# Attention of the first layer: a third transposed-probability buffer and deferred value matmuls for the windowed pairs

A Trainium2 kernel in raw Bass, reviewed for correctness before it was run.

## The reference

~~~python
import math
import jax
import jax.numpy as jnp
from jax import lax
import numpy as np
D_MODEL = 1024
BATCH = 1
SEQ = 1024
DEPTH = 2
CHUNK = 64
HEAD_DIM = 64
A_Q_HEADS = 8
A_KV_HEADS = 2
A_WINDOW = 128
A_WINDOW_CHUNKS = A_WINDOW // CHUNK
B_HEADS = 8
SB_BLOCK = 128
C_HEADS = 16
C_LEFT_CHUNKS = 8
C_REL_CLIP = 256
C_REL_SIZE = (CHUNK - 1) + C_REL_CLIP + 1
T5_BUCKETS = 32
T5_MAX_DIST = 128
N_GROUPS = 4
EXPERTS_PER_GROUP = 8
N_EXPERTS = N_GROUPS * EXPERTS_PER_GROUP
D_EXPERT = 512
MOE_TOP_K = 2
MOE_BLOCK = 128
DEEPNORM_ALPHA = (2 * DEPTH) ** 0.25
DEEPNORM_BETA = (8 * DEPTH) ** -0.25
LN_EPS = 1e-5
NEG_INF = -1e30
N_EVEN = (DEPTH + 1) // 2
N_ODD = DEPTH // 2
A_Q_W = A_Q_HEADS * HEAD_DIM
A_KV_W = A_KV_HEADS * HEAD_DIM
B_W = B_HEADS * HEAD_DIM
AB_SPLIT_SIZES = (A_Q_W, A_KV_W, A_KV_W, B_W, B_W, B_W)
AB_IN = sum(AB_SPLIT_SIZES)
AB_OUT = A_Q_W + B_W
C_W = C_HEADS * HEAD_DIM
kernel_name = "hybrid_swa_stickbreak_chunkattn_hmoe"
def layer_norm(x, g, b):
    xf = x.astype(jnp.float32)
    mu = jnp.mean(xf, axis=-1, keepdims=True)
    var = jnp.mean(jnp.square(xf - mu), axis=-1, keepdims=True)
    y = (xf - mu) * lax.rsqrt(var + LN_EPS) * g.astype(jnp.float32) + b.astype(jnp.float32)
    return y.astype(x.dtype)
def t5_bucket(rel):
    nb = T5_BUCKETS // 2
    max_exact = nb // 2
    ret = jnp.where(rel > 0, nb, 0)
    n = jnp.abs(rel)
    nf = jnp.maximum(n, 1).astype(jnp.float32)
    large = max_exact + (jnp.log(nf / max_exact) / math.log(T5_MAX_DIST / max_exact)
                         * (nb - max_exact)).astype(jnp.int32)
    large = jnp.minimum(large, nb - 1)
    return ret + jnp.where(n < max_exact, n, large)
def swa_sink_attention(q, k, v, sinks, t5_bias):
    b, s = q.shape[0], q.shape[1]
    nc = s // CHUNK
    grp = A_Q_HEADS // A_KV_HEADS
    band = A_WINDOW_CHUNKS * CHUNK
    qc = q.reshape(b, nc, CHUNK, A_KV_HEADS, grp, HEAD_DIM)
    def band_of(t):
        tc = t.reshape(b, nc, CHUNK, A_KV_HEADS, HEAD_DIM)
        parts = [jnp.pad(tc, ((0, 0), (n, 0), (0, 0), (0, 0), (0, 0)))[:, :nc]
                 for n in range(A_WINDOW_CHUNKS - 1, -1, -1)]
        return jnp.concatenate(parts, axis=2)
    kb, vb = band_of(k), band_of(v)
    scores = jnp.einsum('bcqkgd,bcskd->bckgqs', qc, kb).astype(jnp.float32) * HEAD_DIM ** -0.5
    qi = jnp.arange(CHUNK)
    kj = jnp.arange(band)
    rel = (kj[None, :] - (band - CHUNK)) - qi[:, None]
    bias = t5_bias[t5_bucket(rel)].astype(jnp.float32)
    bias = jnp.transpose(bias, (2, 0, 1)).reshape(A_KV_HEADS, grp, CHUNK, band)
    key_pos = jnp.arange(nc)[:, None] * CHUNK - (band - CHUNK) + kj[None, :]
    valid = (key_pos >= 0)[None, :, None, None, None, :]
    scores = jnp.where(valid, scores + bias, NEG_INF)
    sink = sinks.astype(jnp.float32).reshape(A_KV_HEADS, grp)[None, None, :, :, None, None]
    m = jnp.maximum(jnp.max(scores, axis=-1, keepdims=True), sink)
    p = jnp.exp(scores - m)
    probs = p / (jnp.sum(p, axis=-1, keepdims=True) + jnp.exp(sink - m))
    out = jnp.einsum('bckgqs,bcskd->bcqkgd', probs.astype(vb.dtype), vb)
    return out.reshape(b, s, A_Q_W)
def stick_breaking_attention(q, k, v):
    b, s = q.shape[0], q.shape[1]
    nblk = s // SB_BLOCK
    scale = HEAD_DIM ** -0.5
    qh = jnp.transpose(q, (0, 2, 1, 3)).astype(jnp.float32)
    kh = jnp.transpose(k, (0, 2, 1, 3)).astype(jnp.float32)
    vh = jnp.transpose(v, (0, 2, 1, 3))
    q_blocks = jnp.transpose(qh.reshape(b, B_HEADS, nblk, SB_BLOCK, HEAD_DIM), (2, 0, 1, 3, 4))
    key_pos = jnp.arange(s)
    def one_block(args):
        qb, i = args
        z = jnp.einsum('bhqd,bhsd->bhqs', qb, kh) * scale
        qpos = i * SB_BLOCK + jnp.arange(SB_BLOCK)
        causal = (key_pos[None, :] < qpos[:, None])[None, None]
        log_keep = jnp.where(causal, jax.nn.log_sigmoid(-z), 0.0)
        later = lax.cumsum(log_keep, axis=3, reverse=True) - log_keep
        w = jnp.where(causal, jnp.exp(jax.nn.log_sigmoid(z) + later), 0.0)
        return jnp.einsum('bhqs,bhsd->bhqd', w.astype(vh.dtype), vh)
    out = lax.map(one_block, (q_blocks, jnp.arange(nblk)))
    return jnp.transpose(out, (1, 0, 3, 2, 4)).reshape(b, s, B_W)
def chunk_band_attention(q, k, v, rel_table):
    b, s = q.shape[0], q.shape[1]
    nc = s // CHUNK
    left = C_LEFT_CHUNKS * CHUNK
    band = left + CHUNK
    kp = jnp.pad(k, ((0, 0), (left, 0), (0, 0), (0, 0)))
    vp = jnp.pad(v, ((0, 0), (left, 0), (0, 0), (0, 0)))
    qi = jnp.arange(CHUNK)
    kj = jnp.arange(band)
    dist = qi[:, None] + left - kj[None, :]
    idx = jnp.clip(dist, -(CHUNK - 1), C_REL_CLIP) + (CHUNK - 1)
    bias = rel_table[:, idx].astype(jnp.float32)
    scale = HEAD_DIM ** -0.5
    def one_chunk(c):
        start = c * CHUNK
        qc = lax.dynamic_slice_in_dim(q, start, CHUNK, axis=1)
        kc = lax.dynamic_slice_in_dim(kp, start, band, axis=1)
        vc = lax.dynamic_slice_in_dim(vp, start, band, axis=1)
        sc = jnp.einsum('bqhd,bshd->bhqs', qc, kc).astype(jnp.float32) * scale + bias
        valid = (start - left + kj) >= 0
        sc = jnp.where(valid[None, None, None, :], sc, NEG_INF)
        p = jax.nn.softmax(sc, axis=-1)
        return jnp.einsum('bhqs,bshd->bqhd', p.astype(vc.dtype), vc)
    out = lax.map(one_chunk, jnp.arange(nc))
    return jnp.transpose(out, (1, 0, 2, 3, 4)).reshape(b, s, C_W)
def ab_mixer(x, w_in, w_out, sinks, t5_bias):
    b, s, _ = x.shape
    proj = x @ w_in
    splits = list(np.cumsum(AB_SPLIT_SIZES)[:-1])
    qa, ka, va, qb, kb, vb = jnp.split(proj, splits, axis=-1)
    ya = swa_sink_attention(qa.reshape(b, s, A_Q_HEADS, HEAD_DIM),
                            ka.reshape(b, s, A_KV_HEADS, HEAD_DIM),
                            va.reshape(b, s, A_KV_HEADS, HEAD_DIM), sinks, t5_bias)
    yb = stick_breaking_attention(qb.reshape(b, s, B_HEADS, HEAD_DIM),
                                  kb.reshape(b, s, B_HEADS, HEAD_DIM),
                                  vb.reshape(b, s, B_HEADS, HEAD_DIM))
    return jnp.concatenate([ya, yb], axis=-1) @ w_out
def c_mixer(x, w_in, w_out, rel_table):
    b, s, _ = x.shape
    q, k, v = jnp.split(x @ w_in, 3, axis=-1)
    y = chunk_band_attention(q.reshape(b, s, C_HEADS, HEAD_DIM),
                             k.reshape(b, s, C_HEADS, HEAD_DIM),
                             v.reshape(b, s, C_HEADS, HEAD_DIM), rel_table)
    return y @ w_out
def hier_moe(x, w_group, b_group, w_router, b_router, w_gate, w_up, w_down):
    b, s, d = x.shape
    n = b * s
    xt = x.reshape(n, d)
    g_logits = (xt @ w_group).astype(jnp.float32) + b_group.astype(jnp.float32)
    g_prob = jax.nn.softmax(g_logits, axis=-1)
    g_sel = jnp.argmax(g_logits, axis=-1)
    g_gate = jnp.take_along_axis(g_prob, g_sel[:, None], axis=1)
    e_logits = jnp.einsum('nd,gde->nge', xt, w_router).astype(jnp.float32) + b_router.astype(jnp.float32)
    e_logits = jnp.take_along_axis(e_logits, g_sel[:, None, None], axis=1)[:, 0]
    top_val, top_idx = lax.top_k(e_logits, MOE_TOP_K)
    weights = g_gate * jax.nn.softmax(top_val, axis=-1)
    expert_ids = g_sel[:, None] * EXPERTS_PER_GROUP + top_idx
    n_pairs = n * MOE_TOP_K
    tok = jnp.repeat(jnp.arange(n, dtype=jnp.int32), MOE_TOP_K)
    eid = expert_ids.reshape(-1).astype(jnp.int32)
    wt = weights.reshape(-1)
    order = jnp.argsort(eid)
    se = eid[order]
    counts = jnp.bincount(eid, length=N_EXPERTS)
    padded = ((counts + MOE_BLOCK - 1) // MOE_BLOCK) * MOE_BLOCK
    starts = jnp.cumsum(counts) - counts
    pends = jnp.cumsum(padded)
    pstarts = pends - padded
    dest = pstarts[se] + (jnp.arange(n_pairs) - starts[se])
    n_rows = n_pairs + N_EXPERTS * MOE_BLOCK
    n_blocks = n_rows // MOE_BLOCK
    row_tok = jnp.full((n_rows,), n, dtype=jnp.int32).at[dest].set(tok[order])
    row_w = jnp.zeros((n_rows,), jnp.float32).at[dest].set(wt[order])
    block_e = jnp.minimum(jnp.searchsorted(pends, jnp.arange(n_blocks) * MOE_BLOCK, side='right'),
                          N_EXPERTS - 1)
    x_pad = jnp.concatenate([xt, jnp.zeros((1, d), xt.dtype)], axis=0)
    xr = x_pad[row_tok].reshape(n_blocks, MOE_BLOCK, d)
    def expert_block(args):
        xb, e = args
        h = jax.nn.silu(xb @ w_gate[e]) * (xb @ w_up[e])
        return h @ w_down[e]
    out = lax.map(expert_block, (xr, block_e)).reshape(n_rows, d)
    y = jax.ops.segment_sum(out * row_w[:, None], row_tok, num_segments=n + 1)[:n]
    return y.astype(x.dtype).reshape(b, s, d)
def setup_inputs(seed: int = 0) -> dict:
    key = jax.random.key(seed)
    ks = jax.random.split(key, 18)
    f32 = jnp.float32
    nrm = lambda k, shape, sc: jax.random.normal(k, shape, f32) * sc
    return {
        "x": nrm(ks[0], (BATCH, SEQ, D_MODEL), 1.0),
        "ab_w_in": nrm(ks[1], (N_EVEN, D_MODEL, AB_IN), D_MODEL ** -0.5),
        "ab_w_out": nrm(ks[2], (N_EVEN, AB_OUT, D_MODEL), AB_OUT ** -0.5 * DEEPNORM_BETA),
        "ab_sinks": nrm(ks[3], (N_EVEN, A_Q_HEADS), 0.5),
        "t5_bias": nrm(ks[4], (T5_BUCKETS, A_Q_HEADS), 0.5),
        "c_w_in": nrm(ks[5], (N_ODD, D_MODEL, 3 * C_W), D_MODEL ** -0.5),
        "c_w_out": nrm(ks[6], (N_ODD, C_W, D_MODEL), C_W ** -0.5 * DEEPNORM_BETA),
        "c_rel_bias": nrm(ks[7], (N_ODD, C_HEADS, C_REL_SIZE), 0.5),
        "ln_gain": 1.0 + nrm(ks[8], (DEPTH, 2, D_MODEL), 0.02),
        "ln_bias": nrm(ks[9], (DEPTH, 2, D_MODEL), 0.02),
        "moe_w_group": nrm(ks[10], (DEPTH, D_MODEL, N_GROUPS), D_MODEL ** -0.5),
        "moe_b_group": nrm(ks[11], (DEPTH, N_GROUPS), 0.01),
        "moe_w_router": nrm(ks[12], (DEPTH, N_GROUPS, D_MODEL, EXPERTS_PER_GROUP), D_MODEL ** -0.5),
        "moe_b_router": nrm(ks[13], (DEPTH, N_GROUPS, EXPERTS_PER_GROUP), 0.01),
        "moe_w_gate": nrm(ks[14], (DEPTH, N_EXPERTS, D_MODEL, D_EXPERT), D_MODEL ** -0.5),
        "moe_w_up": nrm(ks[15], (DEPTH, N_EXPERTS, D_MODEL, D_EXPERT), D_MODEL ** -0.5),
        "moe_w_down": nrm(ks[16], (DEPTH, N_EXPERTS, D_EXPERT, D_MODEL), D_EXPERT ** -0.5 * DEEPNORM_BETA),
    }
def reference(x, ab_w_in, ab_w_out, ab_sinks, t5_bias, c_w_in, c_w_out, c_rel_bias,
              ln_gain, ln_bias, moe_w_group, moe_b_group, moe_w_router, moe_b_router,
              moe_w_gate, moe_w_up, moe_w_down):
    for layer in range(DEPTH):
        j = layer // 2
        if layer % 2 == 0:
            mix = ab_mixer(x, ab_w_in[j], ab_w_out[j], ab_sinks[j], t5_bias)
        else:
            mix = c_mixer(x, c_w_in[j], c_w_out[j], c_rel_bias[j])
        x = layer_norm(DEEPNORM_ALPHA * x + mix, ln_gain[layer, 0], ln_bias[layer, 0])
        ffn = hier_moe(x, moe_w_group[layer], moe_b_group[layer], moe_w_router[layer],
                       moe_b_router[layer], moe_w_gate[layer], moe_w_up[layer], moe_w_down[layer])
        x = layer_norm(DEEPNORM_ALPHA * x + ffn, ln_gain[layer, 1], ln_bias[layer, 1])
    return x
_drawn_inputs = setup_inputs
def setup_inputs(seed=0):
    import zlib
    import numpy as np
    out = dict(_drawn_inputs(seed))
    spreads = {}
    factors = {'ab_sinks': 25.416,
     'c_rel_bias': 2.957,
     'moe_b_group': 17.033,
     'moe_b_router': 7.258,
     't5_bias': 2.956}
    for name, (base, spread) in spreads.items():
        noise = np.random.default_rng([zlib.crc32(name.encode()), seed]).standard_normal(out[name].shape)
        drawn = base * np.exp(spread * noise) if base else spread * noise
        out[name] = jnp.asarray(drawn.astype(out[name].dtype))
    for name, factor in factors.items():
        out[name] = (out[name] * factor).astype(out[name].dtype)
    return out
~~~

## The kernel before

This version passed the check below.

Parts that the change does not touch are left out, as marked.

~~~python
import math
from contextlib import ExitStack
import numpy as np
import concourse.bass as bass
import concourse.mybir as mybir
F32 = mybir.dt.float32
F32R = mybir.dt.float32r
BF16 = mybir.dt.bfloat16
I32 = mybir.dt.int32
ALU = mybir.AluOpType
ACT = mybir.ActivationFunctionType
AX = mybir.AxisListType
P = 128
SEQ = 1024
D = 1024
TILES = SEQ // P
CH = D // P
DH = 64
BANK = 512
CHUNK = 64
ALPHA = 4 ** 0.25
LN_EPS = 1e-5
NEG = -1e30
GROUPS, PER_GROUP = 4, 8
EXPERTS = GROUPS * PER_GROUP
FF = 512
FCH = FF // P
PAIRS = 2 * SEQ
EXTRA = PAIRS // P - 1
BLOCKS = EXPERTS + EXTRA
NO_ROW = 4 * PAIRS
LINE_A, LINE_C = 384, 768
SLOT_W = 4096
KB = 256
AT_X_HI, AT_X_LO, AT_ROWS, AT_WORK = 0, 32, 64, 96
AT_GATE = 185
AT_ROUTE, AT_CHOICE, AT_PICKS = 172.25, 201, 168.25
EARLY, MADE = 2, 1
FILL = 14
ARENA_KB = 202.75
ROUTE_GROUPS = ((0, 1, 2), (3, 4, 5), (6,), (7,))
ENTRY = [2 * group[0] for group in ROUTE_GROUPS]
ENTRIES = 2 * TILES
Q, K, V = "q", "k", "v"
FIRST, EXTRAS = 1, 2
EXPS, MARKS = 1, 2
COUNTS, MARKED = 1, 2
WEIGHTS, PLAN = 1, 2
# ... lines 49 to 65 left out
class Layer:
    def __init__(self, pairs, first, fills):
        self.pairs = pairs
        self.steps = TILES * len(pairs)
        self.jobs = [Job(m, pairs[n]) for m, n in first]
        self.first = len(first)
        self.fills = []
        for f in fills:
            self.fills.append(list(range(len(self.jobs), len(self.jobs) + len(f))))
            self.jobs += [Job(m, pairs[n]) for m, n in f]
        self.index = {(j.m, j.pair.n): i for i, j in enumerate(self.jobs)}
        self.slot = [i if i < 3 else 0 for i in range(len(self.jobs))]
        first = range(self.first)
        halves = [(i, g) for g in range(2) for i in first]
        halves += [(i, g) for i in range(self.first, len(self.jobs)) for g in range(2)]
        self.nth = {half: n for n, half in enumerate(halves)}
        self.nth_split = {}
        for i, g in halves:
            if self.jobs[i].m != V:
                self.nth_split[i, g] = len(self.nth_split)
        self.landed = []
        so_far = [0, 0, 0]
        for i, j in enumerate(self.jobs):
            so_far[self.slot[i]] += 16 * len(j.cols)
            self.landed.append(so_far[self.slot[i]])
        self.pieces = []
        for pair, jobs in zip(pairs, self.fills):
            todo = [(i, g, part) for i in jobs for g in range(2) for part in range(2)]
            for before, after in pair.spread:
                self.pieces.append((todo[:before], todo[before:before + after]))
                todo = todo[before + after:]
            assert not todo
        count = 0
        self.group = []
        for s in range(self.steps):
# ... lines 101 to 104 left out
            if pair.blocks[t] > 4:
                own["high"] = count + 1
            count += len(own)
            self.group.append(own)
    def at(self, s):
        return self.pairs[s // TILES], s % TILES
    def groups_to(self, s):
        return max(self.group[s].values()) + 1
    def needed(self, n):
        return max(self.nth[self.index[Q, n], 1], self.nth[self.index[K, self.pairs[n].kv_from], 1]) + 1
    def before(self, n):
        same = [o.n for o in self.pairs[:n] if o.kv == self.pairs[n].kv]
        return same[-1] if same else None
    def halves_ended(self, s, k):
        return [(i, g) for i, g, part in self.pieces[s][k] if part == 1]
FULL = [(1, 0)] * 4 + [(1, 1)] * 4
EACH = [(1, 0)] * TILES
OTHER = [(1, 0), (0, 0)] * (TILES // 2)
NONE = [(0, 0)] * TILES
LAYERS = (
# ... lines 125 to 144 left out
def build(nc, x, ab_w_in, ab_w_out, ab_sinks, t5_bias, c_w_in, c_w_out, c_rel_bias, ln_gain, ln_bias,
          moe_w_group, moe_b_group, moe_w_router, moe_b_router, moe_w_gate, moe_w_up, moe_w_down, out):
    ctx = ExitStack()
    with ctx:
        def sb(name, shape, dt=F32):
            return ctx.enter_context(nc.sbuf_tensor(name, shape, dt))
        x1_dram = nc.dram_tensor("x1_rows", [SEQ, D], F32).ap()
        x2_dram = nc.dram_tensor("x2_rows", [SEQ, D], F32).ap()
        o_dram = nc.dram_tensor("expert_rows", [PAIRS, D], F32).ap()
        w_dram = nc.dram_tensor("pair_weights", [PAIRS, 1], F32).ap()
        lines_a_dram = nc.dram_tensor("bias_lines_a", [8, LINE_A], F32)
        lines_c_dram = nc.dram_tensor("bias_lines_c", [16, LINE_C], F32)
        lines_a, lines_c = lines_a_dram.ap(), lines_c_dram.ap()
        def bias_rows(line_dram, length, head, width):
            return bass.AP(line_dram, head * length + length - P - width + 1, [[1, P], [1, width]])
        ident = sb("ident", [P, P])
        psum = ctx.enter_context(nc.psum_tensor("psum", [P, 8 * BANK], F32))
# ... lines 162 to 197 left out
        def sems(*names):
            made = [nc.alloc_semaphore(n) for n in names]
            phase_sems.extend(made)
            return made
        def lasting_sems(*names):
            return [ctx.enter_context(nc.semaphore(n)) for n in names]
# ... lines 204 to 262 left out
        class Load:
            def __init__(self):
# ... lines 265 to 269 left out
                tab_in, line_ready, ident_ready, turned, hi_kept, lo_kept, sink_in = sems(
                    "tab_in", "line_ready", "ident_ready", "turned", "hi_kept", "lo_kept", "sink_in")
                self.sink_in = sink_in
                self.early = 0
                def sync(sp):
                    def fetch_rows(t):
                        sp.dma_start(rows_all[:, t, :], x[0, t * P:(t + 1) * P, :]).then_inc(x_in[t], 16)
                    for t in range(4):
                        fetch_rows(t)
                    fetch_job(sp, 0, 0)
                    fetch_rows(4)
                    fetch_job(sp, 0, 1)
                    fetch_rows(5)
                    fetch_job(sp, 0, 2)
                    fetch_rows(6)
                    fetch_rows(7)
                    sp.dma_start(sinks[:], ab_sinks[0:1, :].to_broadcast([P, 8])).then_inc(sink_in, 16)
                def gpsimd(pool):
                    chain = Chain(pool, ident_ready)
                    chain.link(pool.memset(ident[:], 0.0))
                    chain.link(pool.affine_select(out=ident[:], in_=ident[:], compare_op=ALU.not_equal, fill=1.0,
                                                  base=0, pattern=[[-1, P]], channel_multiplier=1))
                    k = Chain(pool, consts_made)
                    k.link(pool.iota(iota_cols[:], pattern=[[1, P]], base=0, channel_multiplier=0,
                                     allow_small_or_imprecise_dtypes=True))
                    k.link(pool.iota(down_cols[:], pattern=[[-1, EXPERTS]], base=EXPERTS, channel_multiplier=0,
                                     allow_small_or_imprecise_dtypes=True))
                    for group, f0 in zip(ROUTE_GROUPS, ENTRY):
                        for c in range(2):
                            f, n = f0 + c * len(group), len(group)
                            k.link(pool.iota(pair_id[:, f:f + n], pattern=[[2 * P, n]], base=2 * P * group[0] + c + 1,
                                             channel_multiplier=2, allow_small_or_imprecise_dtypes=True))
                    k.link(pool.iota(tile_from[:], pattern=[[-P, TILES]], base=0, channel_multiplier=0,
                                     allow_small_or_imprecise_dtypes=True))
                    k.link(pool.memset(ones_bf[:], 1.0))
                    k.link(pool.affine_select(out=before_bf[:], in_=ones_bf[:], compare_op=ALU.is_gt, fill=0.0,
                                              base=0, pattern=[[1, P]], channel_multiplier=-1))
                def scalar(act, split_w, keep_half, first_split):
                    def keep_tile(t):
                        for g in (2 * t, 2 * t + 1):
                            act.wait_ge(turned, g + 1)
                            split_hi(act, cols_of(x_hi, g % 2, g // 2), by_chunk(g % 4)).then_inc(hi_kept, 1)
                    with nc.allow_non_contiguous_dma(reason="32 x 8 table, once"):
                        act.dma_start(t5_tab[0:8, :], t5_bias.rearrange("b h -> h b")).then_inc(tab_in, 16)
                    act.dma_start(rel_tab[0:16, :], c_rel_bias[0]).then_inc(tab_in, 16)
                    keep_tile(0)
                    keep_tile(1)
                    act.wait_ge(line_ready, 1)
                    act.dma_start(lines_a, line_a[0:8, :]).then_inc(lines_a_out, 16)
                    act.dma_start(lines_c, line_c[0:16, :]).then_inc(lines_c_out, 16)
                    keep_tile(2)
                    keep_tile(3)
                    split_w(0)
                    keep_tile(4)
                    split_w(1)
                    keep_half(0, 0)
                    keep_tile(5)
                    split_w(2)
                    keep_half(1, 0)
                    keep_tile(6)
                    keep_tile(7)
                def vector(dve, split_w, keep_half):
                    def keep_tile(t):
                        for g in (2 * t, 2 * t + 1):
                            dve.wait_ge(hi_kept, g + 1)
                            split_lo(dve, cols_of(x_lo, g % 2, g // 2), by_chunk(g % 4),
                                     cols_of(x_hi, g % 2, g // 2)).then_inc(lo_kept, 1)
                    dve.wait_ge(tab_in, 32)
                    edges = [m for m in range(384) if m == 0 or t5_bucket(m - 255) != t5_bucket(m - 256)] + [384]
                    for a, b in zip(edges, edges[1:]):
                        k = t5_bucket(a - 255)
                        dve.tensor_copy(line_a[0:8, LINE_A - b:LINE_A - a],
                                        t5_tab[0:8, k:k + 1].to_broadcast([8, b - a]))
                    dve.tensor_copy(line_c[0:16, 384:768], rel_tab[0:16, 319:320].to_broadcast([16, 384]))
                    dve.tensor_copy(line_c[0:16, 65:384], rel_tab[0:16, 0:319])
                    dve.tensor_copy(line_c[0:16, 0:65],
                                    rel_tab[0:16, 0:1].to_broadcast([16, 65])).then_inc(line_ready, 1)
                    for t in range(4):
                        keep_tile(t)
                    split_w(0)
                    keep_tile(4)
                    split_w(1)
                    keep_half(0, 0)
                    keep_tile(5)
                    split_w(2)
                    keep_half(1, 0)
                    keep_tile(6)
                    keep_half(2, 0)
                    keep_tile(7)
                def tensor(pe, project):
                    def turn_tile(t):
                        pe.wait_ge(x_in[t], 16)
                        for g in (2 * t, 2 * t + 1):
                            if g >= 4:
                                pe.wait_ge(lo_kept, g - 3)
                            transpose_group(pe, bank(g % 4), rows_all[:, g // 2, :], 4 * (g % 2), 4, CH
                                            ).then_inc(turned, 1)
                    def first_halves(i):
                        for part in range(2):
                            project(i, 0, part)
                    pe.wait_ge(ident_ready, 2)
                    for t in range(5):
                        turn_tile(t)
                    first_halves(0)
                    turn_tile(5)
                    first_halves(1)
                    turn_tile(6)
                    first_halves(2)
                    turn_tile(7)
                    pe.wait_ge(lo_kept, 2 * TILES)
                self.half_ready = lambda pe: pe.wait_ge(lo_kept, TILES)
                self.sync, self.gpsimd, self.scalar, self.vector, self.tensor = sync, gpsimd, scalar, vector, tensor
        def attention(layer, lead):
            plan = LAYERS[layer]
            n_a = sum(pair.kind == "a" for pair in plan.pairs)
            n_soft = sum(pair.soft for pair in plan.pairs)
            has_b = n_soft < len(plan.pairs)
            soft_steps = n_soft * TILES
            width, ahead = (256, 1) if n_a else (640, 0)
            WK = AT_WORK
            w_hi = first_w_hi + [place(WK + 32, CH * P, F32R)]
            w_lo = first_w_lo + [place(WK + 40, CH * P, F32R)]
            def w_slot(i):
                return i if i < plan.first else i % 2
            pen = Pen(WK + 12)
            q_hi, q_lo = [pen(SEQ, F32R) for _ in range(2)], [pen(SEQ, F32R) for _ in range(2)]
            k_hi, k_lo = [pen(SEQ, F32R) for _ in range(2)], [pen(SEQ, F32R) for _ in range(2)]
            v_r = [pen(SEQ) for _ in range(2)]
            assert pen.kb == WK + 52
            small = place(WK + 105, 64)
            v_t = place(WK + 4, SEQ)
            if has_b:
                keep = [pen(SEQ) for _ in range(2)]
                left = [[pen(SEQ) for _ in range(2)]]
                probs_t = [[pen(SEQ) for _ in range(2)] for _ in range(2)]
                left.append([pen(SEQ), place(AT_ROWS + 28, SEQ)])
                floor = place(WK + 8, SEQ)
                assert pen.kb <= WK + 89
                pen = Pen(WK + 60)
                biased = [pen(width + 8) for _ in range(2)]
                probs_a = [[pen(width + 8) for _ in range(2)] for _ in range(2)]
                assert pen.kb <= WK + 68
                pen = Pen(WK + 84.25)
                bias = [[pen(width) for _ in range(2)] for _ in range(2)]
                assert pen.kb <= WK + 89
            else:
                bias = [[pen(width) for _ in range(2)] for _ in range(2)]
                biased = [pen(width) for _ in range(2)]
                probs_a = [[pen(width) for _ in range(2)] for _ in range(2)]
                probs_t = [[pen(width) for _ in range(2)] for _ in range(2)]
                probs_t.append([place(WK + 8, width), place(AT_ROWS + 28, width)])
                assert pen.kb <= WK + 89
            low = [[small[:, 2 * par + h:2 * par + h + 1] for h in range(2)] for par in range(2)]
            rowsum = [[small[:, 4 + 2 * par + h:5 + 2 * par + h] for h in range(2)] for par in range(2)]
            recip = [[small[:, 8 + 2 * par + h:9 + 2 * par + h] for h in range(2)] for par in range(2)]
            less_sinks = small[:, 16:24]
            last_values = [small[:, 24 + TILES * b:24 + TILES * (b + 1)] for b in range(2)]
            (hi_ready, lo_ready, proj_done, hi_kept, proj_kept, o_ready, y_kept, bias_ready, dve_seq, pool_seq,
             consts_ready, s_ready0, s_ready1, s_read0, s_read1, low_ready0, low_ready1, e_ready0, e_ready1,
             p_ready0, p_ready1, t_ready0, t_ready1, t_copied0, t_copied1, bias_in0,
             bias_in1) = sems(*[f"{s}_{layer}" for s in (
                 "hi_ready", "lo_ready", "proj_done", "hi_kept", "proj_kept", "o_ready", "y_kept", "bias_ready",
                 "dve_seq", "pool_seq", "consts_ready", "s_ready0", "s_ready1", "s_read0", "s_read1", "low_ready0",
                 "low_ready1", "e_ready0", "e_ready1", "p_ready0", "p_ready1",
                 "t_ready0", "t_ready1", "t_copied0", "t_copied1", "bias_in0", "bias_in1")])
            s_ready, s_read = (s_ready0, s_ready1), (s_read0, s_read1)
            low_ready, e_ready = (low_ready0, low_ready1), (e_ready0, e_ready1)
            p_ready = (p_ready0, p_ready1)
            t_ready, t_copied = (t_ready0, t_ready1), (t_copied0, t_copied1)
            bias_in = (bias_in0, bias_in1)
            B_TURN, B_PROJ, B_OUT = 4, 6, 7
            def need(eng, sem, n):
                if n > 0:
                    eng.wait_ge(sem, n)
            def probs_of(s, h):
                pair, t = plan.at(s)
                if pair.soft:
                    return probs_a[s % 2][h][:, ahead:]
                return left[s % 2][h][:, SEQ - pair.blocks[t] * P:]
            deferred = 0 if has_b else TILES * (len(plan.pairs) - 1)
            def turned_at(s):
                return (2 - s) % 3 if s < deferred else s % 2
            def last_at(s):
                return max([o for o in range(max(s - 3, 0), s) if turned_at(o) == turned_at(s)], default=-1)
            def b_of(pair):
                return pair.n % 2
            def score_pieces(pair, t, h):
                nk = pair.blocks[t] * P
                first = nk if nk <= BANK else nk // 2
                start = 2 * h * BANK + (0 if nk <= BANK else BANK - first)
                return start, [(a, first) for a in range(0, nk, first)]
            def score_cols(pair, t, h):
                start, _ = score_pieces(pair, t, h)
                return psum[:, start:start + pair.blocks[t] * P]
            def high(pair, t):
                return pair.blocks[t] > 4
            def job_bank(i, g):
                return bank(6 + plan.nth[i, g] % 2 if i < plan.first else B_PROJ)
            def half_cols(g):
                return slice(g * BANK, (g + 1) * BANK)
            block = open_block()
            @block.sync
            def _(sp):
                def fetch_bias(n):
                    pair = plan.pairs[n]
                    if n == 0:
                        sp.wait_ge(lines_a_out if pair.kind == "a" else lines_c_out, 16)
                    for h in range(2):
                        need(sp, s_read[h], TILES * (n - 1))
                    for h in range(2):
                        head = pair.p + 4 * h if pair.kind == "a" else 2 * pair.p + h
                        rows = (bias_rows(lines_a_dram, LINE_A, head, width) if pair.kind == "a" else
                                bias_rows(lines_c_dram, LINE_C, head, width))
                        sp.dma_start(bias[n % 2][h], rows).then_inc(bias_in[n % 2], 16)
                lead.sync(sp)
                fetch_bias(0)
                for n in range(len(plan.pairs)):
                    for at, i in enumerate(plan.fills[n]):
                        need(sp, lo_ready, (i if plan.slot[i - 1] == plan.slot[i] else 1) - lead.early)
                        fetch_job(sp, layer, i)
                        if at == 0 and n + 1 < n_soft:
                            fetch_bias(n + 1)
                sp.wait_ge(proj_done, 2 * len(plan.jobs))
                for c in range(4):
                    fetch_out(sp, layer, c)
            @block.tensor
            def _(pe):
                def project(i, g, part):
                    steps = ((w_hi[w_slot(i)], x_hi), (w_hi[w_slot(i)], x_lo), (w_lo[w_slot(i)], x_hi))
                    for a in range(12 * part, 12 * part + 12):
                        k, c = a // CH, a % CH
                        if a == 0:
                            n = plan.nth[i, g]
                            need(pe, proj_kept, n - (1 if n <= 2 * plan.first else 0))
                            need(pe, hi_ready, i + 1 - lead.early)
                            if i == 0 and g == 0:
                                lead.half_ready(pe)
                        if k == 2 and c == 0:
                            need(pe, lo_ready, i + 1 - lead.early)
                        w, xs = steps[k]
                        mm = pe.matmul(job_bank(i, g), w[:, c * P:(c + 1) * P], xs[:, c, half_cols(g)],
                                       start=(a == 0), stop=(a == 23))
                    if part == 1:
                        mm.then_inc(proj_done, 1)
                def scores(s):
                    pair, t = plan.at(s)
                    if t == 0:
                        pe.wait_ge(proj_kept, plan.needed(pair.n))
                    for h in range(2):
                        need(pe, s_read[h], s)
                    b, kv, k0 = pair.n % 2, pair.kv, pair.key0(t)
                    places = [score_pieces(pair, t, h) for h in range(2)]
                    done = [None, None]
                    for a, w in places[0][1]:
                        for k, (qs, ks) in enumerate(((q_hi, k_hi), (q_lo, k_hi), (q_hi, k_lo))):
                            for h in range(2):
                                own = slice(DH * h, DH * (h + 1))
                                at = places[h][0] + a
                                done[h] = pe.matmul(psum[:, at:at + w], qs[b][own, t * P:(t + 1) * P],
                                                    ks[kv][own, k0 + a:k0 + a + w], start=(k == 0), stop=(k == 2))
                    for h in range(2):
                        done[h].then_inc(s_ready[h], 1)
                def turn(s, h, what):
                    pair, t = plan.at(s)
                    g = 0 if what == "low" else 1
                    if what == "low":
                        pe.wait_ge(p_ready[h], s + 1)
                    need(pe, t_copied[h], plan.group[s][what])
                    for b in range(4 * g, min(pair.blocks[t], 4 * g + 4)):
                        mm = pe.transpose(bank(B_TURN + h)[:, (b - 4 * g) * P:(b - 4 * g + 1) * P],
                                          probs_of(s, h)[:, b * P:(b + 1) * P], ident[:])
                    mm.then_inc(t_ready[h], 1)
                def turn_values(s, h):
                    pair, _ = plan.at(s)
                    pe.wait_ge(proj_kept, 2 * plan.index[V, pair.n] + 2)
                    need(pe, t_copied[h], plan.group[s]["values"])
                    for j in range(4):
                        mm = pe.transpose(bank(B_TURN + h)[:, j * P:(j + 1) * P],
                                          v_t[:, (4 * h + j) * P:(4 * h + j + 1) * P], ident[:])
                    mm.then_inc(t_ready[h], 1)
                def apply(s):
                    pair, t = plan.at(s)
                    if t % 4 == 0:
                        need(pe, y_kept, s // 4)
                    for h in range(2):
                        pe.wait_ge(t_copied[h], plan.groups_to(s))
                    kt = pair.key0(t) // P
                    for b in range(pair.blocks[t]):
                        for h in range(2):
                            mm = pe.matmul(bank(B_OUT)[DH * h:DH * (h + 1), (t % 4) * P:(t % 4 + 1) * P],
                                           v_r[pair.kv][:, (kt + b) * P + DH * h:(kt + b) * P + DH * (h + 1)],
                                           probs_t[turned_at(s)][h][:, b * P:(b + 1) * P],
                                           start=(b == 0), stop=(b == pair.blocks[t] - 1))
                    mm.then_inc(o_ready, 1)
                lead.tensor(pe, project)
                for i in range(plan.first):
                    for part in range(2):
                        project(i, 1, part)
                scores(0)
                for s in range(plan.steps):
                    pair, t = plan.at(s)
                    if s == 0:
                        for piece in plan.pieces[s][0]:
                            project(*piece)
                    if s + 1 < plan.steps:
                        scores(s + 1)
                    if s > 0:
                        for piece in plan.pieces[s][0]:
                            project(*piece)
                    for h in range(2):
                        turn(s, h, "low")
                    if "values" in plan.group[s]:
                        for h in range(2):
                            turn_values(s, h)
                    for piece in plan.pieces[s][1]:
                        project(*piece)
                    ahead_of_high = high(pair, t) and s + 1 < plan.steps and not plan.pieces[s][1]
                    if ahead_of_high:
                        apply(s - 1)
                    if high(pair, t):
                        for h in range(2):
                            turn(s, h, "high")
                    if s > deferred and not ahead_of_high:
                        apply(s - 1)
                    if 0 < s <= deferred and s % 2 == 0:
                        apply(s - 2)
                        apply(s - 1)
                apply(plan.steps - 1)
            def keep_turned(eng, copy, s, h, what):
# ... lines 599 to 601 left out
                need(eng, o_ready, last_at(s) + 1)
                copy(probs_t[turned_at(s)][h][:, a:b], bank(B_TURN + h)[:, 0:b - a]).then_inc(t_copied[h], 1)
            def free_for(eng, i):
                job = plan.jobs[i]
# ... lines 606 to 613 left out
            def _(act):
# ... lines 615 to 619 left out
                def keep_half(i, g):
# ... lines 621 to 628 left out
                    elif job.m == K:
                        act.copy(k_hi[kv][:, cols], job_bank(i, g)).then_inc(hi_kept, 1)
                    if g == 1 and i != plan.first - 1 and plan.first <= i + 2 < len(plan.jobs):
                        split_w(i + 2)
                def keep_values(s, h):
# ... lines 634 to 647 left out
                def sigmoid(s, h):
                    pair, t = plan.at(s)
                    act.wait_ge(s_ready[h], s + 1)
                    if s == soft_steps:
                        act.wait_ge(lines_c_out, 16)
                    if s > soft_steps:
                        act.wait_ge(p_ready[h], s)
                    act.activation(keep[h][:, 0:pair.blocks[t] * P], score_cols(pair, t, h), ACT.Sigmoid, scale=-1.0
# ... lines 656 to 685 left out
            def _(dve):
# ... lines 687 to 690 left out
                def keep_half(i, g):
# ... lines 692 to 704 left out
                    else:
# ... lines 706 to 711 left out
                        else:
                            value_steps(job.pair, job_bank(i, g), g)
                    if g == 1 and i != plan.first - 1 and plan.first <= i + 2 < len(plan.jobs):
                        split_w(i + 2)
                def value_steps(pair, values, g):
# ... lines 717 to 750 left out
                def product(s, h):
                    pair, t = plan.at(s)
                    nk = pair.blocks[t] * P
                    dve.wait_ge(s_read[h], s + 1)
                    if s == soft_steps:
                        dve.wait_ge(consts_ready, 1)
                        for o in range(2):
# ... lines 758 to 808 left out
            def _(pool):
                lead.gpsimd(pool)
                chain = Chain(pool, pool_seq)
                for n in range(n_soft):
                    pool.wait_ge(bias_in[n % 2], 32 * (n // 2 + 1))
                    first = CHUNK if n_a else 0
                    for h in range(2):
                        if first:
                            pool.memset(bias[n % 2][h][0:CHUNK, width - first:width], NEG)
                        pool.memset(bias[n % 2][h][0:CHUNK, 0:CHUNK], NEG)
                        ins = pool.memset(bias[n % 2][h][CHUNK:P, width - first - CHUNK:width], NEG)
                    ins.then_inc(bias_ready, 1)
                if has_b:
                    pool.wait_ge(lo_ready, 3)
                    pool.wait_ge(bias_ready, n_soft)
# ... lines 824 to 853 left out
        AT_W_HI, AT_W_LO = AT_WORK + 12, AT_WORK + 44
        class MixerOut:
            def __init__(self, layer, moe):
# ... lines 857 to 874 left out
                N_PAR = 9
                T, G, E = TILES, GROUPS, EXPERTS
                most = 2 * max(len(group) for group in ROUTE_GROUPS)
                pen = Pen(AT_ROUTE)
                gmax, gkey, m1, m2, gap, gate, near = [pen(T) for _ in range(7)]
# ... lines 880 to 908 left out
                B_TURN, B_LOG, B_LIST, B_COUNT, B_EXTRA = 4, 6, 7, 3, 3
# ... lines 910 to 951 left out
                def tensor(pe):
# ... lines 953 to 981 left out
                    def lists(g):
                        for i in range(2 * len(ROUTE_GROUPS[g])):
                            f = ENTRY[g] + i
                            pe.wait_ge(ones_sent, f + 1)
# ... lines 986 to 1048 left out
                    ranks(3)
                    pe.wait_ge(chosen_sent, len(ROUTE_GROUPS) + 1)
                    pe.matmul(bank(B_COUNT)[:, 0:E], ones_bf[:], so_far[:, T, :], start=True, stop=True
                              ).then_inc(counted, 1)
# ... lines 1053 to 1086 left out
                def vector(dve):
                    chain = Chain(dve, chain_sem)
                    L = chain.link
# ... lines 1090 to 1137 left out
                    def choose(g, parts=(0, 1)):
                        group = ROUTE_GROUPS[g]
                        t0, nt, f0 = group[0], len(group), ENTRY[g]
                        ts = slice(t0, t0 + nt)
                        lg = logits[:, ts, 0:G]
# ... lines 1143 to 1191 left out
                        ins = dve.tensor_tensor(so_far[:, t + 1, :], so_far[:, t, :], chosen[:, t, :], ALU.add)
                        if g == len(ROUTE_GROUPS) - 1:
                            ins.then_inc(chosen_sent, 1)
                        else:
                            L(ins)
                    def select(g):
                        nt, f0 = len(ROUTE_GROUPS[g]), ENTRY[g]
                        fs = slice(f0, f0 + 2 * nt)
                        dve.wait_ge(rank_ready, g + 1)
# ... lines 1201 to 1244 left out
                    L(dve.tensor_copy(count_row, bank(B_COUNT)[:, 0:E]))
                    dve.wait_ge(list_done, len(ROUTE_GROUPS))
                    L(dve.tensor_scalar(empty, bank(B_LIST)[:, 0:E], 0.0, float(NO_ROW), ALU.is_equal, ALU.mult))
                    L(dve.scalar_tensor_tensor(out=listed, in0=bank(B_LIST)[:, 0:E], scalar=-1.0, in1=empty,
# ... lines 1249 to 1256 left out
                def pair_weights(dve):
                    chain = Chain(dve, chain_sem, dve_links[0])
                    L = chain.link
# ... lines 1260 to 1267 left out
                def plan_extras(dve):
                    chain = Chain(dve, chain_sem, dve_links[0])
                    L = chain.link
# ... lines 1271 to 1284 left out
                def mark_extras(dve):
                    chain = Chain(dve, chain_sem, dve_links[0])
                    L = chain.link
# ... lines 1288 to 1307 left out
                def keep_extras(dve):
                    chain = Chain(dve, chain_sem, dve_links[0])
                    L = chain.link
# ... lines 1311 to 1328 left out
        class Moe:
            def __init__(self, layer):
                self.layer = layer
                self.n = f"_e{layer}"
                self.raw_in = [[nc.alloc_semaphore(f"raw{w}{side}{self.n}") for side in "lr"] for w in range(3)]
# ... lines 1334 to 1338 left out
                self.sems = [nc.alloc_semaphore(s + self.n) for s in names]
                self.extra_sems = [nc.alloc_semaphore(s + self.n) for s in extra_names]
# ... lines 1341 to 1358 left out
            def run(self, before, combine):
# ... lines 1360 to 1369 left out
                ALL_DOWN = 1 + EXPERTS + 1
                hi_ready, lo_ready, used = (hi0, hi1, hi2), (lo0, lo1, lo2), (gate_done, up_done, down_done)
                rows_in, y_out = (rows_in0, rows_in1), (y_out0, y_out1)
                GATE, UP, DOWN = 0, 1, 2
                B_GATE, B_UP, B_XT, B_HT, B_Y = (0, 1), 2, 3, 5, 6
# ... lines 1375 to 1390 left out
                LAST = EXPERTS - 1
                picks, tail = combine.picks, (combine.tail_hi, combine.tail_lo)
                HALF = SLOT_W // 2
# ... lines 1394 to 1731 left out
                def _(dve):
# ... lines 1733 to 1752 left out
                    def step(e, i, b, last):
# ... lines 1754 to 1781 left out
                        else:
                            split_half(DOWN, e, 1)
                            count.append(extra_count(dve))
                            combine.split_early(dve, 0)
                            if combine.last:
# ... lines 1787 to 1802 left out
                    def place_weights():
                        pairs = slot_rows[:, LAST, 1:2]
                        chain.link(dve.tensor_copy(last_pair, pairs))
                        chain.link(dve.tensor_scalar(pair_tile, pairs, 8, None, ALU.arith_shift_right))
                        chain.link(dve.tensor_copy(pair_tile_f, pair_tile))
                        chain.link(dve.tensor_scalar(last_pair, last_pair, float(TILES), None, ALU.mult))
# ... lines 1809 to 2135 left out
_INS = ["x", "ab_w_in", "ab_w_out", "ab_sinks", "t5_bias", "c_w_in", "c_w_out", "c_rel_bias", "ln_gain", "ln_bias",
        "moe_w_group", "moe_b_group", "moe_w_router", "moe_b_router", "moe_w_gate", "moe_w_up", "moe_w_down"]
def kernel(**inputs):
# ... lines 2139 to 2142 left out
    for name in _INS:
        a = np.ascontiguousarray(inputs[name])
        arrays[f"in_{name}"] = a
        args.append(nc.dram_tensor(f"in_{name}", a.shape, mybir.dt.from_np(a.dtype), kind="ExternalInput").ap())
    out = nc.dram_tensor("out_rows", (1, SEQ, D), F32, kind="ExternalOutput").ap()
# ... lines 2148 to 2151 left out
~~~

## The change

The all-soft second layer already rotates three `probs_t` buffers and issues its value matmuls two steps at a time on even steps. This change gives the mixed layer the same schedule for its windowed-softmax steps by setting `deferred = soft_steps` when `has_b` holds. The third buffer pair needs only `width` columns per head, so it is placed in the `keep` area, which belongs to the stick-breaking pairs that come afterwards. The rotation is now written as `(deferred - s) % 3`, so that it meets the two-buffer rotation `s % 2` correctly at the switch.

~~~diff
--- before.py
+++ after.py
@@ -401,8 +401,9 @@
             if has_b:
                 keep = [pen(SEQ) for _ in range(2)]
                 left = [[pen(SEQ) for _ in range(2)]]
                 probs_t = [[pen(SEQ) for _ in range(2)] for _ in range(2)]
+                probs_t.append([place(WK + 56, width), place(WK + 57, width)])
                 left.append([pen(SEQ), place(AT_ROWS + 28, SEQ)])
                 floor = place(WK + 8, SEQ)
                 assert pen.kb <= WK + 89
                 pen = Pen(WK + 60)
@@ -445,11 +446,11 @@
                 pair, t = plan.at(s)
                 if pair.soft:
                     return probs_a[s % 2][h][:, ahead:]
                 return left[s % 2][h][:, SEQ - pair.blocks[t] * P:]
-            deferred = 0 if has_b else TILES * (len(plan.pairs) - 1)
+            deferred = soft_steps if has_b else TILES * (len(plan.pairs) - 1)
             def turned_at(s):
-                return (2 - s) % 3 if s < deferred else s % 2
+                return (deferred - s) % 3 if s < deferred else s % 2
             def last_at(s):
                 return max([o for o in range(max(s - 3, 0), s) if turned_at(o) == turned_at(s)], default=-1)
             def b_of(pair):
                 return pair.n % 2
~~~

## The check

The check is the build for the chip, then a run in the instruction-level simulator with its race detector on. The run must end, and the outputs must be finite and agree with the reference within bounds. The ways it can end:

A. it passes
B. a data race: two accesses to the same memory (SBUF, PSUM or DRAM) that nothing orders, a PSUM bank conflict among them
C. a semaphore race: a wait that different increments can meet, or an increment or clear that is not ordered with a wait and can change what the wait sees
D. deadlock or hang: instructions wait on each other for ever, whether the build finds the cycle, the simulator stops, or the run times out
E. NaN or inf turns up in an output or on the way
F. wrong values: finite, but they differ from the reference by more than the check allows
G. a read of memory that was never written or still holds another tile's data, or an access out of bounds
H. the build refuses the kernel: no space, an operand or instruction that the hardware rules do not allow, or a check of the builder such as low-precision accumulation
I. the chip stops the program with an error

## The review, before the run

**Placement.** `assert pen.kb == WK + 52` fixes the start of `keep`. Each `pen(SEQ)` takes 4 KB, so `keep[0]` is WK+52..56 and `keep[1]` is WK+56..60. The new `place(WK + 56, width)` and `place(WK + 57, width)` take 1 KB each, both inside `keep[1]`. The aliasing is safe only if the last read of `probs_t[2]` precedes the first sigmoid of a stick-breaking step.

**The switch at `soft_steps`.** Eight A heads make four pairs, so `soft_steps` and `deferred` are 32.
- `turned_at(30) = (32 - 30) % 3 = 2`, so step 30 is the last user of `probs_t[2]`.
- Its matmuls come from `if 0 < s <= deferred and s % 2 == 0`, at s = 32: `apply(30)`, then `apply(31)`.
- In PE order these follow `turn(32, h, "low")`, which waits `p_ready[h]` at 33. That count needs the product of step 32, which needs `sigmoid(32, h)`.
- `sigmoid(32, 1)` writes at least `keep[1][:, 0:128]`, which is `probs_t[2][0][:, 0:128]`.

So the sigmoid overwrites step 30's first 128 columns for head 0 before `apply(30)` can read them. This is certain from the program order. Adding an `o_ready` wait to `sigmoid(32, 1)` would only make a cycle.

**What orders the accesses.**
- The write of `sigmoid(32, 1)` reaches `apply(30)` through `s_read`, the product and `p_ready`. That pair is ordered, but the values are wrong.
- `sigmoid(33, 1)` writes two blocks, again over `probs_t[2][0]`. Its shown waits are `s_ready[1]` at 34 and `p_ready[1]` at 33.
- PE issues `scores(33)` at the top of iteration 32, before `apply(30)` at the end of it. `p_ready` comes from the product of step 32, which does not follow `apply(30)` either. Nothing shown makes ACT wait for `o_ready` at 31 first.
- `keep_turned(32)` would not help: `last_at(32)` is 29, so it waits for 30. On the shown code the PE read and the ACT write therefore look unordered.
- `sigmoid(32, 1)` against the copy of step 30 into `probs_t[2][0]` is also doubtful. `scores(32)` is issued before `turn(31)` waits for that copy. If DVE does the copy, two engines may write with no order. The engine is in hidden lines.

**Start of the layer.** `turned_at(0)` is 2, so the new area is written at step 0, and `last_at(0) = -1` means no `o_ready` wait. `sigmoid` at `s == soft_steps` waits `lines_c_out`, which suggests that the `keep` area also holds the source of the `lines_c` DMA. Layer 0's `fetch_bias(0)` waits only `lines_a_out`. If `line_c` reaches WK+56, the first copy races with that DMA. Its address is hidden.

**Checked and found safe.**
- Reuse within the soft steps: `last_at(s) = s - 3`, and that step's apply is issued by iteration s-1 or s-2, before `turn(s)`. There is no cycle.
- Hand-over of buffers 0 and 1: `last_at(32) = 29` was applied at step 30. `last_at(33) = 31` is applied at step 32, before `turn(33)`.
- Every step is applied once: 30 and 31 at s = 32, then 32 at s = 33 through `s > deferred`.
- `y_kept`: `apply(4k+3)` still ends at iteration 4k+4, and `apply(4k+4)` moves later, to 4k+6.
- Layer 1: `deferred` is 56 and 56 % 3 = 2, so its rotation is unchanged.
- Width: an A tile needs at most two blocks, 256 columns, which fits. The dtype is unchanged.
- `biased` and `probs_a` start at WK+60 and do not touch the new buffers.

**Least trust:** `probs_t.append([place(WK + 56, width), place(WK + 57, width)])` together with the late `apply(30)`. The values are already lost, but the race detector should speak during the run, before outputs are compared. Only a hidden `o_ready` wait on ACT before `sigmoid(33, 1)` would leave plain wrong values.

Chances: A 3%, B 79%, C 2%, D 3%, E 1%, F 9%, G 2%, H 1%, I 0%.

Forecast: B.

## The result

The version failed with a data race.

~~~text
RaceCondition: Single-core race (core 0)
WRITE(arena_46_94) without proper synchronization with prior op WRITE(arena_53_101) which is Activation instruction #173, but this WRITE is only synchronized with Activation instructions through #171.
Prior Instruction I-3643 : ACT TensorCopy wait:S[o_ready_0]>=28 out=[dt.float32@arena_53_101_set:[[256, 128], [1, 256]]] in=[dt.float32@psum_set+2048:[[4096, 128], [1, 256]]]  update:S[t_copied0_0]++1
Current Instruction I-3652 : ACT Activation wait:S[lines_c_out]>=16 out=[dt.float32@arena_46_94_set:[[1024, 128], [1, 128]]] in=[dt.float32@psum_set+1024:[[4096, 128], [1, 128]], 0, -1, 0] func=ActivationFunctionType.Sigmoid  update:S[s_read1_0]++1
~~~

## The repair

A later version passed the same check. Against the failing version:

~~~diff
--- before.py
+++ after.py
@@ -441,19 +441,19 @@
             B_TURN, B_PROJ, B_OUT = 4, 6, 7
             def need(eng, sem, n):
                 if n > 0:
                     eng.wait_ge(sem, n)
             def probs_of(s, h):
                 pair, t = plan.at(s)
                 if pair.soft:
                     return probs_a[s % 2][h][:, ahead:]
                 return left[s % 2][h][:, SEQ - pair.blocks[t] * P:]
-            deferred = soft_steps if has_b else TILES * (len(plan.pairs) - 1)
+            deferred = TILES * ((n_soft if has_b else len(plan.pairs)) - 1)
             def turned_at(s):
                 return (deferred - s) % 3 if s < deferred else s % 2
             def last_at(s):
                 return max([o for o in range(max(s - 3, 0), s) if turned_at(o) == turned_at(s)], default=-1)
             def b_of(pair):
                 return pair.n % 2
             def score_pieces(pair, t, h):
                 nk = pair.blocks[t] * P
                 first = nk if nk <= BANK else nk // 2
~~~

## Why

**The two instructions.** The later one waits `S[lines_c_out]>=16` and runs `func=ActivationFunctionType.Sigmoid`. `sigmoid` takes that wait only `if s == soft_steps`. Its update of `s_read1_0` and its input at `psum_set+1024`, column 2 * 1 * `BANK`, make it head 1. With four windowed pairs `soft_steps` is 32, so this is `sigmoid(32, 1)`, which writes `keep[1][:, 0:128]`.

The earlier one is an ACT copy of 256 columns from `psum_set+2048`, which is bank 4, or `B_TURN` of head 0. Its wait `S[o_ready_0]>=28` is `last_at(s) + 1`, so `last_at(s)` is 27. In the changed rotation `(deferred - s) % 3` with `deferred` 32, steps 27 and 30 both give 2. The copy therefore belongs to step 30 and fills `probs_t[2][0]`.

**The overlap.** `keep[1]` covers WK+56 to WK+60, and `place(WK + 56, width)` puts `probs_t[2][0]` at WK+56 to WK+57. The first 128 columns are the same bytes. `keep[0]` ends at WK+56, so head 0's sigmoid does not touch them. The tensor names agree: 46 and 53 differ by seven, and the new buffer is the seventh allocation after `keep[1]`, if the names count allocations.

**Why nothing orders them.** `sigmoid(32, 1)` waits for `s_ready[1]` at 33, which `scores(32)` raises. PE issues `scores(32)` in iteration 31, before `turn(31, h, "low")`, the first shown wait that covers step 30's copies. Earlier PE waits, such as those of `apply(28)` and `apply(29)` in iteration 30, reach only step 29. The tool puts ACT's knowledge of its own finished work at #171, while the copy is #173. Both writes are on ACT, and the detector does not accept program order there.

**The fault beneath.** `deferred = soft_steps` keeps the third buffer in use until step 30 and holds `apply(30)` back to the end of iteration 32. That is after `turn(32, h, "low")`, which waits for `p_ready` at 33. By the shown `product` and `probs_of`, that count depends on `sigmoid(32, h)`. `apply(30)` would thus read columns already overwritten. No run got that far.

**The repair.** The single changed line sets layer 0's `deferred` to 8 * (4 - 1) = 24.
- Buffer 2 is now used by steps 1, 4, ..., 22. Step 22 is read by `apply(22)` at s = 24, after its `t_copied` waits.
- Steps 24 to 31 use `s % 2` and apply one step late, so the last windowed pair does not write `probs_t[2]`; `apply(22)` in iteration 24 is its last read.
- `scores(32)` follows `apply(22)` in PE order, so the existing `s_ready[1]` wait of `sigmoid(32, 1)` covers both the copy and the read.
- At the new switch, `last_at(24)` is 21 and `last_at(25)` is 23. Step 23 is applied at s = 24, before `turn(25)`.

This cures the fault: the aliasing stays, but the lifetimes no longer meet. No wait was added to quiet the check. For layer 1, with eight pairs, the line still gives 56. The placement line and the `% 3` rotation were left as they were.

**Not settled.** What #171 is, since much of the ACT code is left out. Whether the detector would also have flagged `sigmoid(33, 1)` against `apply(30)`, and how far the outputs would have been off, is not run.

## On a chip

Yes, by the order in the code: `apply(30)` comes after a wait that depends on `sigmoid(32, 1)`, so it would multiply sigmoid values in place of head 0's probabilities for at least 128 keys. For the reported pair alone, two writes on ACT, nothing shown settles whether they could land out of order; the Trainium skill's page "VectorE: DVE Perf Modes" measures stale same-engine reads after writes, but not two ScalarE writes.

## The review in hindsight

The letter and the cause were right. What decided it was laying `place(WK + 56, width)` over `keep[1]`, finding step 30 as the last user of `probs_t[2]`, and seeing `apply(30)` fall behind `sigmoid(32, 1)`.

The ranking of the races had a real flaw. The review called `sigmoid(33, 1)` against `apply(30)` unordered on the shown code and put it first. The pair the tool named stood below it as doubtful: "If DVE does the copy, two engines may write with no order." That assumed that two writes on one engine need no semaphore. ACT did the copy, and the detector objected all the same. The reason the review gave for that pair, that "`scores(32)` is issued before `turn(31)` waits for that copy", is why the wait fell short.

It follows that "Only a hidden `o_ready` wait on ACT before `sigmoid(33, 1)` would leave plain wrong values" was also wrong, since the race at step 32 stops the check even with that wait. The kernel's own `Chain` objects on Pool and DVE, which by their use seem to link successive instructions of one engine through a semaphore (the class is left out), hinted that program order on those engines was not being relied on.

The doubt about step 0 and the `lines_c` DMA did not come true: the run passed step 0's copy and stopped only at step 32.

## What to carry to other kernels

When a buffer is placed over memory that a later phase uses, find its last writer and last reader by step number, then the first write of the next phase, and trace the waits between them. Work issued ahead, such as scores for the next step, lets the next phase start earlier than the loop suggests, and deferred reads end the old phase later. Two ScalarE writes to overlapping bytes needed a semaphore path for this race detector, although both were on one engine. Here, ending the deferral one pair early supplied that path without a new wait.
